# A change to a kernel

A Trainium2 kernel in Tile. Each change is traced through the code before it is run; then its result is given, and at the end why.

## The inputs

From the reference program:

~~~python
D_MODEL = 1024
BATCH = 1
SEQ = 1024
DEPTH = 1
EPS = 1e-6
POOL_WINDOWS = (2, 4, 8, 16)
N_POOL_GROUPS = len(POOL_WINDOWS)
POOL_WIDTH = D_MODEL // 2
POOL_GC = POOL_WIDTH // N_POOL_GROUPS
HEAD_DIM = 64
N_Q_HEADS = (D_MODEL // 2) // HEAD_DIM
N_KV_HEADS = 2
GROUP = N_Q_HEADS // N_KV_HEADS
ATTN_WIDTH = N_Q_HEADS * HEAD_DIM
KV_WIDTH = N_KV_HEADS * HEAD_DIM
WINDOW = 128
BLOCK = 128
NEG_INF = -1e30
ROPE_THETA = 500000.0
ROT_DIM = HEAD_DIM // 4
N_BRANCHES = 2
GATE_WIDTH = N_BRANCHES * D_MODEL
IN_SPLITS = (POOL_WIDTH, POOL_WIDTH + ATTN_WIDTH, POOL_WIDTH + ATTN_WIDTH + KV_WIDTH,
             POOL_WIDTH + ATTN_WIDTH + 2 * KV_WIDTH)
IN_WIDTH = POOL_WIDTH + ATTN_WIDTH + 2 * KV_WIDTH + GATE_WIDTH
D_FF = 4 * D_MODEL
kernel_name = "hybrid_pool_swa_sink_gated_block"
_drawn_inputs = setup_inputs
def setup_inputs(seed: int = 0) -> dict:
    key = jax.random.key(seed)
    ks = jax.random.split(key, 16)
    nrm = jax.random.normal
    f32 = jnp.float32
    def gain(k):
        return 1.0 + 0.1 * nrm(k, (DEPTH, D_MODEL), f32)
    return {
        "x": nrm(ks[0], (BATCH, SEQ, D_MODEL), f32),
        "g_mix_pre": gain(ks[1]),
        "w_in": nrm(ks[2], (DEPTH, D_MODEL, IN_WIDTH), f32) * D_MODEL ** -0.5,
        "b_in": 0.02 * nrm(ks[3], (DEPTH, IN_WIDTH), f32),
        "w_pool": nrm(ks[4], (DEPTH, N_POOL_GROUPS, POOL_GC, POOL_GC), f32) * POOL_GC ** -0.5,
        "pool_scale": 1.0 + 0.1 * nrm(ks[5], (DEPTH, POOL_WIDTH), f32),
        "attn_sinks": 0.5 * nrm(ks[6], (DEPTH, N_Q_HEADS), f32),
        "w_branch_pool": nrm(ks[7], (DEPTH, POOL_WIDTH, D_MODEL), f32) * POOL_WIDTH ** -0.5,
        "w_branch_attn": nrm(ks[8], (DEPTH, ATTN_WIDTH, D_MODEL), f32) * ATTN_WIDTH ** -0.5,
        "w_out": nrm(ks[9], (DEPTH, D_MODEL, D_MODEL), f32) * D_MODEL ** -0.5,
        "g_mix_post": gain(ks[10]),
        "g_mlp_pre": gain(ks[11]),
        "w_up": nrm(ks[12], (DEPTH, D_MODEL, D_FF), f32) * D_MODEL ** -0.5,
        "w_down": nrm(ks[13], (DEPTH, D_FF, D_MODEL), f32) * D_FF ** -0.5,
        "g_mlp_post": gain(ks[14]),
    }
def setup_inputs(seed=0):
    import zlib
    import numpy as np
    out = dict(_drawn_inputs(seed))
    spreads = {}
    factors = {'b_in': 3.3, 'attn_sinks': 8.0}
    for name, (base, spread) in spreads.items():
        noise = np.random.default_rng([zlib.crc32(name.encode()), seed]).standard_normal(out[name].shape)
        drawn = base * np.exp(spread * noise) if base else spread * noise
        out[name] = __import__('jax').numpy.asarray(drawn.astype(out[name].dtype))
    for name, factor in factors.items():
        out[name] = (out[name] * factor).astype(out[name].dtype)
    return out
~~~

## The kernel

This version passes the check below. Parts that the changes do not touch are left out, as marked.

~~~python
import numpy as np
from contextlib import ExitStack
import concourse.bass as bass
import concourse.tile as tile
from concourse import mybir
from concourse._compat import with_exitstack
F32 = mybir.dt.float32
F32R = mybir.dt.float32r
AF = mybir.ActivationFunctionType
ALU = mybir.AluOpType
AX = mybir.AxisListType
P = 128
S = 1024
D = 1024
NT = S // P
NK = D // P
EPS = 1e-6
NEG = -1e30
WINDOWS = (2, 4, 8, 16)
NH = 8
HD = 64
ROT = 16
THETA = 500000.0
F = 4096
NF = F // P
HEAD_ORDER = (0, 4, 1, 5, 2, 6, 3, 7)
PASSES = ((0, 0), (0, 1), (1, 0))
C_ID = 0
C_MASK = C_ID + P
C_COS = C_MASK + 2 * P
C_SIN = C_COS + NT * 8
C_CNT = C_SIN + NT * 8
C_N = C_CNT + 16
V_G = 0
V_BU = V_G + 8
V_BG = V_BU + 4
V_PS = V_BG + 16
V_ONE = V_PS + 4
V_N = V_ONE + 1
@with_exitstack
def block_kernel(ctx: ExitStack, tc, xt, x, consts, vecs, sinks, b_qkv, g_post, g_mlp, g_mlp_post,
                 w_qkv, w_u, w_g, w_pool, w_bp, w_ba, w_o, w_up, w_dn, x1_dram, spill, wbp_dram, f_dram, out):
    nc = tc.nc
    act, dve, pool, pe = nc.scalar, nc.vector, nc.gpsimd, nc.tensor
    cp = ctx.enter_context(tc.tile_pool(name="cp", bufs=1))
    bcp = ctx.enter_context(tc.tile_pool(name="bcp", bufs=2))
    st = ctx.enter_context(tc.tile_pool(name="st", bufs=3))
    wp = ctx.enter_context(tc.tile_pool(name="wp", bufs=6))
# ... lines 49 to 55 stand in the diff
        return f"{s}_{cnt[0]}"
    def stage(shape):
        return st.tile([P] + shape, F32, tag="st", name=nm("st"))
    def wslot(shape):
        return wp.tile([P] + shape, F32R, tag="wh", name=nm("wh"))
    yp_pool = tc.tile_pool(name="yy", bufs=4, side="right")
    yy = yp_pool.__enter__()
    ga_ = ctx.enter_context(tc.tile_pool(name="ga", bufs=6))
    ap_pool = tc.tile_pool(name="ap", bufs=1)
    ap_ = ap_pool.__enter__()
    def at(tag, bufs, shape, dt=F32):
        return ap_.tile([P] + shape, dt, tag=tag, name=nm(tag), bufs=bufs)
    def bank(tag, shape=None):
        return psum["pool"].tile([P] + (shape or [512]), F32, tag=tag, name=nm(tag), bufs=psum["bufs"][tag])
    def small(n=8, tag="sm"):
        return sp.tile([P, n], F32, tag=tag, name=nm(tag))
    def flat(t):
        return t.rearrange("p a b -> p (a b)")
    def f32(ap):
        return ap.bitcast(F32)
    def split(hi, lo, src, eng=dve, first=None):
        if first is None:
            act.copy(hi, src)
        else:
            first.tensor_copy(hi, src)
        eng.tensor_tensor(lo, src, f32(hi), ALU.subtract)
    def rsqrt(out_r, sums, n):
        s = small()
        act.activation(s[:, :n], sums, AF.Sqrt, scale=1.0 / D, bias=eps)
        ms = small()
        dve.tensor_scalar(ms[:, :n], sums, 1.0 / D, EPS, ALU.mult, ALU.add)
        r = small()
        dve.reciprocal(r[:, :n], s[:, :n])
        t = small()
        if n == 1:
            dve.scalar_tensor_tensor(t[:, :1], r[:, :1], r[:, :1], ms[:, :1], ALU.mult, ALU.mult)
        else:
            dve.tensor_tensor(t[:, :n], r[:, :n], r[:, :n], ALU.mult)
            dve.tensor_tensor(t[:, :n], t[:, :n], ms[:, :n], ALU.mult)
        dve.tensor_scalar(t[:, :n], t[:, :n], -0.5, 1.5, ALU.mult, ALU.add)
        dve.tensor_tensor(out_r, r[:, :n], t[:, :n], ALU.mult)
    ROOT_D = D ** -0.5
    def rsqrt_sum(out_r, a, b, n=1):
        s = small()
        ms = small()
        if n == 1:
            act.activation(s[:, :1], a, AF.Sqrt, bias=b)
            dve.tensor_tensor(ms[:, :1], a, b, ALU.add)
        else:
            dve.tensor_tensor(ms[:, :n], a, b, ALU.add)
            act.activation(s[:, :n], ms[:, :n], AF.Sqrt)
        r = small()
        dve.reciprocal(r[:, :n], s[:, :n])
        t = small()
        if n == 1:
            dve.scalar_tensor_tensor(t[:, :1], r[:, :1], r[:, :1], ms[:, :1], ALU.mult, ALU.mult)
        else:
            dve.tensor_tensor(t[:, :n], r[:, :n], r[:, :n], ALU.mult)
            dve.tensor_tensor(t[:, :n], t[:, :n], ms[:, :n], ALU.mult)
        dve.tensor_scalar(t[:, :n], t[:, :n], -0.5, 1.5, ALU.mult, ALU.add)
        dve.tensor_tensor(out_r, r[:, :n], t[:, :n], ALU.mult)
    cst = cp.tile([P, C_N], F32, name="cst")
    vec = cp.tile([P, V_N], F32, name="vec")
    snk = cp.tile([P, NH], F32, name="snk")
    nsnk = cp.tile([P, NH], F32, name="nsnk")
    r1 = cp.tile([P, NT], F32, name="r1")
# ... lines 122 to 143 left out
    def mm_q(n, k, bq):
        for j, (xh, h) in enumerate(PASSES):
# ... lines 146 to 149 left out
    def mm_kv(n, k, joint=False):
        for j, (xh, h) in enumerate(PASSES):
# ... lines 152 to 160 left out
    def scaled(t, xs, gk, th, a, b):
        src = xs[:, th * 512 + a:th * 512 + b]
# ... lines 163 to 166 left out
    def square_row(n):
        t = at(*(("qkv", 3) if n % 2 == 0 else ("s4", 4)), [S])
        nc.sync.dma_start(t, x[n])
        act.activation(t, t, AF.Square, accum_out=ssq[:, n:n + 1])
    for k in range(NK):
        xs = at("s4", 4, [S])
# ... lines 173 to 194 left out
        kv = wkv[-1]
# ... lines 196 to 202 left out
        split(kv[:, 0, k % 2, :], kv[:, 1, k % 2, :], ws[:, 512:])
# ... lines 204 to 216 left out
    for n in range(3, NT):
# ... lines 218 to 222 left out
    khi = at("khi", 1, [S], F32R)
    klo = at("klo", 1, [S], F32R)
# ... lines 225 to 227 left out
    def tf_of(n):
        if n not in tfs:
            tfs[n] = flat(yy.tile([P, 2, 512], F32, tag="y", name=nm("tf"))) if n in (2, 3, 7) else at("qkv", 3, [1024])
# ... lines 231 to 235 left out
    def rotate(n):
        tf = tf_of(n)
        t = tf[:, :768].rearrange("p (h d) -> p h d", d=HD)
# ... lines 239 to 249 left out
    def split_v(src, tag, bufs):
        t = at(tag, bufs, [6, HD], F32R)
        pool.memset(f32(t[:, ::5, :]), 0.0)
        split(t[:, 1::3, :], t[:, 2:4, :], src, pool, pool)
        return flat(t)
    def post_qkv(n):
        tf = tfs.pop(n)
        t = tf[:, :768].rearrange("p (h d) -> p h d", d=HD)
# ... lines 258 to 266 left out
        vf = at("vf", 3, [2, HD])
# ... lines 268 to 270 left out
        if n:
            dv = at("df", 1, [2, HD])
            pool.tensor_tensor(dv, vf, vfs.pop(n - 1), ALU.subtract)
            dvs[n] = split_v(dv, "dv", 3)
    scores = {}
    SCALE = HD ** -0.5
# ... lines 277 to 281 left out
    def score(n, g):
        qt = qts[n]
        k0 = max(n - 1, 0) * P
        nk = 2 * P if n else P
        if g == 0:
            scores[n] = at("s8", 3, [2, 4, P])
        s4 = scores[n][:, :, 2 * g:2 * g + 2, :]
        sb = bank("sc", [2, 2, 256])
        for i in range(2):
            m = 2 * g + i
            for j, (qx, kx) in enumerate(((0, klo), (1, khi), (0, khi))):
                for kv in range(2):
                    r = slice(kv * HD, (kv + 1) * HD)
                    pe.matmul(sb[:, kv, i, :nk], qt[r, qx, m * P:(m + 1) * P], kx[r, k0:k0 + nk],
                              start=j == 0, stop=j == 2)
        act.copy(s4, sb[:, :, :, nk - P:nk])
        prev[n, g] = s4, sb[:, :, :, :P] if n else wide(neg)
    prev, soft = {}, {}
    def score_prev(n, g):
        s4, other = prev.pop((n, g))
        dve.copy_predicated(s4, wide(from_prev), other)
    def softmax_max(n):
        s8 = scores[n].rearrange("p a b k -> p (a b) k")
        nmx, es, den = (sp.tile([P, NH], F32, tag=t, name=nm(t)) for t in ("nmx", "es", "den"))
        dve.tensor_reduce(nmx, s8, AX.X, ALU.max)
        dve.scalar_tensor_tensor(nmx, nmx, -SCALE, nsnk, ALU.mult, ALU.min)
        dve.tensor_tensor(es, snk, nmx, ALU.add)
        soft[n] = s8, nmx, es, den
    def softmax_exp(n, heads):
        s8, nmx, es, den = soft[n]
        if heads[0] == 0:
            act.activation(es, es, AF.Exp)
        for h in heads:
            act.activation(s8[:, h], s8[:, h], AF.Exp, scale=SCALE, bias=nmx[:, h:h + 1], accum_out=den[:, h:h + 1])
    def softmax_scale(n):
        s8, nmx, es, den = soft.pop(n)
        dve.tensor_tensor(den, den, es, ALU.add)
        dve.reciprocal(den, den)
        dve.tensor_tensor(s8, s8, den.unsqueeze(2).broadcast_to([P, NH, P]), ALU.mult)
    probs = {}
    def attend_t(n):
        s8 = scores.pop(n)
        pt = [at("s4", 4, [NH, P], F32R) for _ in range(2)]
        bs = bank("sc", [2, 4, P])
        for kv in range(2):
            for m in range(4):
                pe.transpose(bs[:, kv, m], s8[:, kv, m], ident)
        split(*(flat(t) for t in pt), bs.rearrange("p a b k -> p (a b k)"))
        probs[n] = pt, None
    def attend_own(n):
        if n:
            pt = probs[n][0]
            pc = [at("s4", 4, [NH, P], F32R) for _ in range(2)]
            for t, s in zip(pc, pt):
                dve.tensor_tensor(t, f32(s), own_t.unsqueeze(1).broadcast_to([P, NH, P]), ALU.mult)
            probs[n] = pt, pc
    WINDOW = ((HD, 0), (3 * HD, 4 * HD))
    def attend_v(n):
        pt, pc = probs.pop(n)
        yt = yy.tile([P, 2, 512], F32, tag="y", name=nm("yt"))
        vp = ((vs[n - 1], pt), (dvs[n], pc)) if n else ((vs[0], pt),)
        yb = bank("sc", [2, 512])
        mms = [(kv, v, p, ph) for v, p in vp for ph in range(2) for kv in range(2)]
        for j, (kv, v, p, ph) in enumerate(mms):
            c = WINDOW[kv][ph]
# ... lines 347 to 354 stand in the diff
        nc.sync.dma_start(row.rearrange("(n p) -> p n", p=P), r1)
        nc.sync.dma_start(rb, row.unsqueeze(0).broadcast_to([P, S]))
    def load_w(src, shape):
        ws = stage(shape)
        nc.sync.dma_start(ws, src)
        hi, lo = wslot(shape), wslot(shape)
        split(hi, lo, ws)
        return hi, lo
    def mm_fm(bs, whi, wlo, rhs, nk):
        for k in range(nk):
            for th in range(2):
                for hl in range(2):
                    pe.matmul(bs[th], whi[:, k, :], rhs(k, hl, th), start=k == 0 and hl == 0, stop=False)
            for th in range(2):
                pe.matmul(bs[th], wlo[:, k, :], rhs(k, 0, th), start=False, stop=k == nk - 1)
    def xr(k, hl, th):
        return xs_[k][th][:, hl, :]
    OPERAND = {1: "B11", 2: "B21", 3: "B22", 4: "T4", 5: "T1", 6: "T2", 7: "T3"}
    class Pairs:
        def __init__(self, src, big, result, close_first, close0, close1, close_third):
            self.src, self.big, self.result = src, big, result
            self.close_first, self.close0, self.close1 = close_first, close0, close1
            self.close_third = close_third
            self.chain, self.fifth, self.f1 = {}, {}, {}
            self.X = {n: [None] * 4 for n in OPERAND.values()}
            self.raw, self.w, self.sums, self.f0, self.b1 = {}, {}, {}, {}, {}
        def load(self, f, t=None):
            t = stage([NK, P]) if t is None else t
            nc.sync.dma_start(t, self.src[f])
            self.raw[f] = t
        def operand(self, p, i):
            r0, r1_ = self.raw[2 * p], self.raw.get(2 * p + 1)
            if i in (5, 6, 3):
                if p not in self.sums:
                    self.sums[p] = ga_.tile([P, 2, 4, P], F32, tag="ga", name=nm("ws"))
                    dve.tensor_tensor(self.sums[p][:, 0], r1_[:, :4], r1_[:, 4:], ALU.add)
                src, s2 = self.sums[p][:, 0], self.sums[p][:, 1]
                if i == 6:
                    dve.tensor_tensor(s2, src, r0[:, :4], ALU.subtract)
                    src = s2
                elif i == 3:
                    src = r0[:, 4:]
                    dve.tensor_tensor(src, src, s2, ALU.subtract)
            elif i == 7:
                src = r0[:, :4]
                dve.tensor_tensor(src, r0[:, :4], r1_[:, :4], ALU.subtract)
            else:
                src = r0[:, :4] if i == 1 else r0[:, 4:] if i == 2 else r1_[:, 4:]
            t = self.big([2, 4, P]) if i in (5, 6, 7) and p else wslot([2, 4, P])
            split(t[:, 0], t[:, 1], src)
            self.w[p, i] = t[:, 0], t[:, 1]
        def both(self, p, i, j, src, tile_):
            hi, lo = tile_([2, 4, P]), tile_([2, 4, P])
            split(hi, lo, src)
            self.w[p, i], self.w[p, j] = (hi[:, 0], lo[:, 0]), (hi[:, 1], lo[:, 1])
        def sums56(self, p):
            r0, r1_ = self.raw[2 * p], self.raw[2 * p + 1]
            t = self.sums[p] = ga_.tile([P, 2, 4, P], F32, tag="ga", name=nm("ws"))
            dve.tensor_tensor(t[:, 0], r1_[:, :4], r1_[:, 4:], ALU.add)
            dve.tensor_tensor(t[:, 1], t[:, 0], r0[:, :4], ALU.subtract)
        def sums37(self, p):
            r0, r1_ = self.raw[2 * p], self.raw[2 * p + 1]
            dve.tensor_tensor(r0[:, 4:], r0[:, 4:], self.sums[p][:, 1], ALU.subtract)
            dve.tensor_tensor(r0[:, :4], r0[:, :4], r1_[:, :4], ALU.subtract)
        def split56(self, p, tile_):
            self.both(p, 5, 6, self.sums.pop(p), tile_)
# ... lines 421 to 426 left out
        def mm(self, b, p, i, kts=range(4), after=False):
            w, xo = self.w[p, i], self.X[OPERAND[i]]
            for kt in kts:
                for j, (wh, xh) in enumerate(PASSES):
# ... lines 431 to 441 left out
        def start(self, p, b, src=None):
# ... lines 443 to 457 left out
        def m4(self, p):
            b = self.chain.pop(p)
            self.mm(b, p, 4, after=True)
            self.close_third(2 * p + 1, self.f1.pop(p), b)
        def m3(self, p):
            f0, b = self.f0.pop(p), self.fifth.pop(p)
# ... lines 464 to 467 left out
        def m2(self, p):
            b = self.b1.pop(p)
            self.mm(b, p, 2, after=True)
            self.close_first(self.f0[p][:, :512], b)
        def rest(self, p, f1, b6, b7, b5, done=(), then=None, b4=None):
            f0 = self.f0.pop(p)
# ... lines 474 to 500 left out
    def flush(todo):
        while todo:
            todo.pop(0)()
    def ar(shape):
        return ga_.tile([P] + shape, F32R, tag="ga", name=nm("ar"))
    def half(p, i):
        if i == 1:
            gt.f0[p] = ga_.tile([P, S], F32, tag="ga", name=nm("f0"))
        f, b = gt.f0[p], bank("mm")
        for kt in range(4):
            gt.mm(b, p, i, (kt,))
            if kt == 1:
                for th in range(2):
                    if hurry[0]:
                        due[th].append(lambda th=th: flush(between[th]))
                    else:
                        flush(between[th])
            yield 3 * 0.227
        act.copy(f[:, 512:] if i == 1 else f[:, :512], b)
        if i == 2:
            nc.sync.dma_start(f_spill(p), gt.f0.pop(p))
    def load_wb(gi):
        ws = stage([D])
        nc.sync.dma_start(ws, w_bp[gi])
        def parts():
            hi, lo = wb[gi] = wslot([D]), wslot([D])
            sc = vec[:, V_PS + gi:V_PS + gi + 1]
            act.activation(hi, ws, AF.Identity, scale=sc)
            dve.scalar_tensor_tensor(lo, ws, sc, f32(hi), ALU.mult, ALU.subtract)
        (lazy if gi > 1 else between[0]).append(parts)
    def wb_mm(gi):
        whi, wlo = wb[gi]
        t = ga_.tile([P, D], F32, tag="ga", name=nm("wt"))
        bs = [bank("mm") for _ in range(2)]
        for dj, b in enumerate(bs):
            if dj:
                yield 3 * 0.227
            for j, (ph, w) in enumerate(((0, whi), (1, whi), (0, wlo))):
                pe.matmul(b, wpts[0][:, ph, gi, :], w[:, dj * 512:(dj + 1) * 512], start=j == 0, stop=j == 2)
        for dj, b in enumerate(bs):
            act.copy(t[:, dj * 512:(dj + 1) * 512], b)
        nc.sync.dma_start(wbp_dram[:, :, gi, :].rearrange("m c n -> c m n"), t.rearrange("c (m n) -> c m n", n=P))
        yield 3 * 0.227
    wpts = []
    spilled = (8, 9, 0, 1, 2, 3, 4, 5)
    def f_spill(p):
        return u_dram[2 * p - 16] if p > 7 else z_dram[2 * p]
    def others():
        for n in range(4, NT):
            bq[n] = bank("mm")
            for k in range(NK):
                mm_q(n, k, bq[n])
                if n == NT - 1 and k == 3:
                    flush(between[0])
                    flush(between[1])
                if k == NK - 1:
                    pre_q(n)
                yield 3 * 0.227
            if n == 5:
                gt.load(2 * spilled[0])
                between[0].append(lambda: gt.operand(spilled[0], 1))
            bkv[n] = bank("mm", [1, 256])
            for k in range(NK):
                mm_kv(n, k)
                if k == NK - 1:
                    pre_kv(n)
                    rotate(n)
                yield 3 * 0.12
        gt.load(2 * spilled[1])
        steps = [(p, i) for p in spilled + (6, 7) for i in (1, 2)]
        for j, (p, i) in enumerate(steps[:16]):
            if j == 0:
                between[0].append(lambda: gt.operand(*steps[1]))
                between[0].append(lambda: gt.operand(*steps[2]))
            between[0].append(lambda j=j: gt.operand(*steps[j + 3]))
            if i == 1:
                gt.load(2 * steps[j + 4][0])
            gi = 3 - j // 4
            if j in (0, 4, 9, 13):
                load_wb(gi)
            yield from half(p, i)
            if j % 4 == 3:
                flush(lazy)
                yield from wb_mm(gi)
    stream = others()
    owed = [0.0]
    def fill(t):
        owed[0] += t
        while owed[0] > 0:
            c = next(stream, None)
            if c is None:
                owed[0] = 0.0
                return
            owed[0] -= c
    chains = {}
# ... lines 596 to 613 stand in the diff
        nc.sync.dma_start(u, u_dram[gi])
    def pool_diff(gi):
        w, (src, step), u = WINDOWS[gi], chains.pop(gi), pool_raw[gi]
        dve.scalar_tensor_tensor(u[:, w - 1:], src[:, w - 1:], 1.0 / w, u[:, w - 1:], ALU.mult, ALU.subtract)
        dve.tensor_tensor(src[:, :w - 1], src[:, :w - 1], cst[:, C_CNT:C_CNT + w - 1], ALU.mult)
        dve.tensor_tensor(u[:, :w - 1], src[:, :w - 1], u[:, :w - 1], ALU.subtract)
    def pool_split(gi):
        ysp[gi] = [flat(yp_tile([2, 512])) for _ in range(2)]
        split(*ysp[gi], pool_raw.pop(gi))
    def gate_first(f, b):
        act.copy(f, b)
    def gate_close(m, f):
        gate_finish(m, f)
    def gate_finish(m, f):
        dve.tensor_tensor(f, f, rb, ALU.mult)
        if m >= 16:
            chains[m - 16] = f, 0
        else:
            gate_sigmoid(m, f)
    def gate_sigmoid(m, f):
        act.activation(f, f, AF.Sigmoid, bias=vec[:, V_BG + m:V_BG + m + 1])
        nc.scalar.dma_start(z_dram[m], f)
    def gate_close_third(m, f, b):
        act.copy(f[:, :512], b)
        gate_close(m, f)
    def gate_result():
        return flat(yy.tile([P, 2, 512], F32, tag="y", name=nm("z")))
    gt = Pairs([w_g[i] for i in range(16)] + [w_u[i] for i in range(4)], ar, gate_result, gate_first, gate_close,
               gate_close, gate_close_third)
    raw_x = {}
    def load_x(kt, place):
        for k in (kt, 4 + kt):
            t = place()
            nc.sync.dma_start(t, xt[k])
            raw_x.setdefault(kt, []).append(t)
    def scale_gate(kt):
        a = raw_x[kt][0]
        act.activation(a, a, AF.Identity, scale=vec[:, V_G + kt:V_G + kt + 1])
    def sum_gate(kt):
        gb = vec[:, V_G + 4 + kt:V_G + 5 + kt]
        a0, a1, b0, b1 = (t[:, th * 512:(th + 1) * 512] for t in raw_x[kt] for th in range(2))
        dve.tensor_tensor(a0, a1, a0, ALU.subtract)
        dve.scalar_tensor_tensor(a1, b1, gb, a1, ALU.mult, ALU.subtract)
        dve.scalar_tensor_tensor(b1, b1, gb, a0, ALU.mult, ALU.subtract)
        dve.scalar_tensor_tensor(b0, b0, gb, b1, ALU.mult, ALU.subtract)
    def split_gate(kt, place):
        for names, src in zip((("T1", "T3"), ("T4", "T2")), raw_x.pop(kt)):
            hi, lo = place(), place()
            split(flat(hi), flat(lo), src)
            for i, n in enumerate(names):
                gt.X[n][kt] = hi[:, i, :], lo[:, i, :]
    for kt in range(4):
        for n, (k, th) in (("B11", (kt, 0)), ("B21", (4 + kt, 0)), ("B22", (4 + kt, 1))):
            gt.X[n][kt] = xs_[k][th]
    LOW, HIGH = range(4), range(4, 8)
    with tc.manual_schedule(engines={mybir.EngineType.PE, mybir.EngineType.DVE, mybir.EngineType.Activation}):
        rsqrt(r1, ssq[:, :NT], NT)
        make_rb()
        act.activation(warm, r1[:, :1], AF.Exp)
        for n in range(4):
            pre_kv(n)
        pre_q(0)
# ... lines 676 to 685 left out
        score_all(0)
        score_prev(0, 0)
        score_prev(0, 1)
        softmax_max(0)
        fill(1.7)
        post_qkv(1)
        fill(0.7)
        softmax_exp(0, range(3))
        fill(2.5)
        score_all(1)
        softmax_exp(0, range(3, 8))
        score_prev(1, 0)
        score_prev(1, 1)
        fill(0.7)
        softmax_scale(0)
        post_qkv(2)
        softmax_max(1)
        wps = stage([4, P])
        nc.sync.dma_start(wps, w_pool)
        wpt = yy.tile([P, 2, 4, P], F32R, tag="y", name="wpt")
        split(wpt[:, 0], wpt[:, 1], wps)
        wpts.append(wpt)
        fill(3.7)
        for n in range(NT):
            attend_t(n)
            attend_own(n)
            flush(due[0])
            if n + 1 < NT:
                early = 1.0 if n > 2 else 0.0
                softmax_exp(n + 1, range(4))
                fill(early)
                softmax_exp(n + 1, range(4, 8))
                softmax_scale(n + 1)
                flush(lazy)
                fill((5.0 if n == 1 else 4.4) - early)
                hurry[0] = True
                fill(1.4)
                hurry[0] = False
            else:
                fill(4.0)
                split_gate(0, lambda: xp.tile([P, 2, 512], F32R, tag="x", name=nm("T")))
            if n == 6:
                scale_gate(0)
                sum_gate(0)
            attend_v(n)
            flush(due[0])
            flush(due[1])
            hurry[0] = n < NT - 3
            fill(1.2 if n < NT - 1 else 0.0)
            hurry[0] = False
            if n + 2 < NT:
                score_all(n + 2)
                score_prev(n + 2, 0)
                score_prev(n + 2, 1)
            flush(due[1])
            fill({5: 2.0, 6: 2.6, 7: 0.0}.get(n, 0.6))
            if n + 3 < NT:
                post_qkv(n + 3)
            if n == 4:
                load_x(0, lambda: at("qkv", 3, [S]))
                gt.load(16, at("qkv", 3, [NK, P]))
            if n == 6:
# ... lines 748 to 753 stand in the diff
        flush(between[0])
# ... lines 755 to 760 stand in the diff
                                                reuse_waits="tile"))
    psum["bufs"] = {"at": 4, "mm": 4}
    gp_pool = tc.tile_pool(name="gp", bufs=17, reuse_waits="tile")
    gp = gp_pool.__enter__()
    def g32(shape):
        return gp.tile([P] + shape, F32, tag="g", name=nm("g"))
    def gr(shape):
        return gp.tile([P] + shape, F32R, tag="g", name=nm("gr"))
    def g_place():
        return g32([S])
    def load_f0(p):
        f = gt.f0[p] = ga_.tile([P, S], F32, tag="ga", name=nm("f0")) if 1 <= p <= 7 else g32([S])
        nc.sync.dma_start(f, f_spill(p))
        if p not in (6, 7):
            nc.gpsimd.dma_start(f[:, :512], f_spill(p)[:, 512:], accum_op=ALU.add)
    def xp_tile(shape):
        return xp.tile([P] + shape, F32R, tag="x", name=nm("wx"))
    def load_pair_of(p):
        gt.load(2 * p)
        gt.load(2 * p + 1, xp.tile([P, NK, P], F32, tag="x", name=nm("r1")) if p < 6 and p % 2 == 0 else g32([NK, P]))
    with tc.manual_schedule(engines={mybir.EngineType.PE, mybir.EngineType.DVE, mybir.EngineType.Activation,
                                     mybir.EngineType.SP}):
        gt.load(19, g32([NK, P]))
        load_x(1, lambda: flat(yy.tile([P, 2, 512], F32, tag="y", name=nm("xr"))))
        load_x(2, g_place)
        gt.m1(6, bank("mm"), ga_.tile([P, S], F32, tag="ga", name=nm("f0")))
        gt.split37(8, wslot)
        gt.m1(7, bank("mm"), ga_.tile([P, S], F32, tag="ga", name=nm("f0")))
        gt.split56(8, wslot)
        gt.sums56(9)
        gt.sums37(9)
        for p in (6, 7):
            gt.m2(p)
            nc.sync.dma_start(f_spill(p), gt.f0.pop(p))
            if p == 6:
                gt.split37(9, ar)
        gt.split56(9, ar)
        gt.operand(8, 4)
        scale_gate(1)
        held = g32([2, 512])
        b3 = {p: bank("at") for p in (8, 9)}
        gt.mm(b3[8], 8, 3)
        sum_gate(1)
        act.copy(held[:, 0, :], b3[8])
        gt.operand(9, 4)
        gt.mm(b3[9], 9, 3)
        act.copy(held[:, 1, :], b3[9])
        split_gate(1, lambda: gr([2, 512]))
        load_x(3, lambda: flat(yy.tile([P, 2, 512], F32, tag="y", name=nm("xr"))))
        scale_gate(2)
        act.activation(warm, r1[:, :1], AF.Sigmoid)
        late_banks = {(p, i): bank(t) for p, i, t in ((8, 6, "mm"), (8, 7, "mm"), (8, 5, "at"), (8, 4, "at"),
                                                      (9, 6, "mm"), (9, 7, "mm"), (9, 5, "at"), (9, 4, "at"))}
        load_f0(8)
        load_f0(9)
        for kt in range(4):
            for (p, i), b in late_banks.items():
                gt.mm(b, p, i, (kt,))
            if kt < 2:
                sum_gate(kt + 2)
                split_gate(kt + 2, lambda: gr([2, 512]))
            if kt == 0:
                scale_gate(3)
                load_pair_of(0)
                load_f0(0)
            if kt == 1:
                gt.sums56(0)
                gt.sums37(0)
                gt.split56(0, xp_tile)
                gt.split37(0, xp_tile)
    f1s = {}
    def early_sums(p):
        f1 = f1s[p] = gate_result()
        u2, v7 = gt.f0[p][:, 512:], f1[:, :512]
        b6, b7, b5, b4 = (late_banks[p, i] for i in (6, 7, 5, 4))
        dve.tensor_tensor(u2, u2, b6, ALU.add)
        if p == 8:
            gt.start(0, bank("mm"))
        dve.tensor_tensor(v7, u2, b7, ALU.add)
        dve.tensor_tensor(f1[:, 512:], v7, b5, ALU.add)
        dve.tensor_tensor(u2, u2, b5, ALU.add)
        dve.tensor_tensor(v7, v7, b4, ALU.add)
    def early_third(p):
        f0 = gt.f0[p]
        dve.tensor_tensor(f0[:, 512:], f0[:, 512:], held[:, p - 8, :], ALU.add)
        gate_close(2 * p, gt.f0.pop(p))
    asp = [[None, None], [None, None]]
# ... lines 848 to 859 stand in the diff
        asp[th][kh] = (hi, lo)
    def attn_lo(th, kh):
        hi, lo = asp[th][kh]
        dve.tensor_tensor(lo, f32(lo), f32(hi), ALU.subtract)
    ORDER = ((0, 0), (1, 0), (0, 1), (1, 1))
    STARTS, STEPS = {1: 1, 2: 3, 3: 0, 4: 2}, {2: (1,), 3: (1, 3), 4: (3, 0), 5: (3, 2), 6: (3, 2)}
    ysp = {}
    MANUAL = {mybir.EngineType.PE, mybir.EngineType.DVE, mybir.EngineType.Activation,
              mybir.EngineType.Pool}
    V, U = slice(512, 1024), slice(0, 512)
    with tc.manual_schedule(engines=MANUAL):
        load_f0(1)
        load_pair_of(1)
        early_sums(8)
        gt.sums56(1)
        gt.sums37(1)
        gt.mm(gt.chain[0], 0, 6, after=True)
        act.copy(gt.f0[0][:, V], gt.chain[0])
        gt.split56(1, xp_tile)
        gt.m5(0, bank("at"))
        early_sums(9)
        gt.operand(0, 4)
        gt.start(1, bank("mm"))
        gt.mm(gt.chain[0], 0, 7, after=True)
        gt.split37(1, wslot)
        gate_finish(17, f1s.pop(8))
        for p in range(1, 7):
            load_f0(p + 1)
            load_pair_of(p + 1)
            if p == 6:
                for o in ORDER:
                    attn_load(*o)
            chain_steps(STEPS.get(p, ()))
            b, c, e = gt.chain[p - 1], gt.chain[p], gt.fifth.pop(p - 1)
            f0, f1 = gt.f0.pop(p - 1), gate_result()
            act.copy(f1[:, V], b)
            dve.tensor_tensor(f1[:, V], f1[:, V], e, ALU.add)
            gt.mm(c, p, 6, after=True)
            gt.sums56(p + 1)
            gt.sums37(p + 1)
            act.copy(gt.f0[p][:, V], c)
            if p in STARTS:
                chain_start(STARTS[p])
            gt.split56(p + 1, xp_tile if p < 6 else ar)
            gt.mm(b, p - 1, 4, after=True)
            act.copy(f1[:, U], b)
            dve.tensor_tensor(f1, f1, rb, ALU.mult)
            gt.operand(p, 4)
            gt.mm(e, p - 1, 3, after=True)
            if p < 6:
                gt.start(p + 1, bank("mm"))
            dve.tensor_tensor(f0[:, V], f0[:, V], e, ALU.add)
            gate_sigmoid(2 * p - 1, f1)
            dve.tensor_tensor(f0, f0, rb, ALU.mult)
            gt.split37(p + 1, wslot)
            gate_sigmoid(2 * p - 2, f0)
            gt.m5(p, bank("at"))
            gt.mm(c, p, 7, after=True)
            if p == 1:
                gate_finish(19, f1s.pop(9))
            if p in (2, 3):
                early_third(p + 6)
    def gate_load(m):
        t = g32([S])
        nc.sync.dma_start(t, z_dram[m])
# ... lines 925 to 932 left out
    def ba_split(m):
        ba_w[m] = wslot([4, P]), wslot([4, P])
        split(*ba_w[m], ba_raw.pop(m))
    def ba_mul(m):
        z = ba_gate.pop(m)
        for th, b in enumerate(ba_bs.pop(m)):
            sl = slice(th * 512, (th + 1) * 512)
            dve.tensor_tensor(z[:, sl], z[:, sl], b, ALU.mult)
        za.append(z)
    with tc.manual_schedule(engines=MANUAL):
        c, e, f0 = gt.chain.pop(6), gt.fifth.pop(6), gt.f0.pop(6)
        f1, g0, g1 = gate_result(), gt.f0.pop(7), gate_result()
# ... lines 945 to 950 left out
        gt.mm(c, 6, 4, after=True)
# ... lines 952 to 955 left out
        gt.mm(e, 6, 3, after=True)
# ... lines 957 to 971 left out
        gt.mm(b7, 7, 4, after=True)
# ... lines 973 to 977 left out
        gt.mm(b5, 7, 3, after=True)
# ... lines 979 to 985 left out
        for m in range(8):
# ... lines 987 to 989 left out
            mm_fm(ba_bs[m], *ba_w[m], lambda k, hl, th: asp[th][k // 2][hl][:, k % 2, :], 4)
# ... lines 991 to 1012 left out
        act.activation(dst, src, AF.Identity, scale=-1.0)
# ... lines 1014 to 1036 left out
    def wo_split(name, c, src, tile_):
        hi, lo = tile_(name + "h"), tile_(name + "l")
        split(hi, lo, flat(src))
# ... lines 1040 to 1047 left out
    def wo_add(t, name, c):
        h, j = {"B11": (0, 0), "B12": (0, 1), "B21": (1, 0), "B22": (1, 1)}[name]
        nc.gpsimd.dma_start(t, wo_rows(c, h, j), accum_op=ALU.add)
    def wo_early(name):
        return yy.tile([P, D], F32R, tag="y", name=nm(name))
# ... lines 1053 to 1059 left out
    def bp_split(m):
        w_of[m] = wslot([4, P]), wslot([4, P])
        split(*w_of[m], wraw_of.pop(m))
    def bp_mul(m):
        zp = gate_of.pop(m)
        for th in range(2):
            sl = slice(th * 512, (th + 1) * 512)
            dve.tensor_tensor(zp[:, sl], zp[:, sl], bs_of[m][th], ALU.mult)
# ... lines 1068 to 1070 left out
    with tc.manual_schedule(engines=MANUAL):
# ... lines 1072 to 1078 left out
        for m in range(8):
# ... lines 1080 to 1084 left out
            mm_fm(bs_of[m], *w_of[m], lambda k, hl, th: ysp[k][hl][:, th * 512:(th + 1) * 512], 4)
# ... lines 1086 to 1116 left out
    def halves(t):
        return t[:, :512], t[:, 512:]
    hs = [None] * NT
    ct, sq2 = [None] * NT, [None] * NT
    def wo_mm(bs, a, w, after=False):
        for t in range(4):
            for k in range(4):
                for j, (ah, wh) in enumerate(PASSES):
# ... lines 1125 to 1127 left out
    osq = sp.tile([P, 2, NT], F32, tag="osq", name="osq", bufs=1)
    nsq = sp.tile([P, NT], F32, tag="nsq", name="nsq", bufs=1)
    orr = sp.tile([P, NT], F32, tag="orr", name="orr", bufs=1)
    ort = sp.tile([P, 7, NT], F32, tag="ort", name="ort", bufs=1)
# ... lines 1132 to 1147 left out
    def load_res(n):
        xres[n] = g32([D])
# ... lines 1150 to 1152 left out
    def out_add(n):
        dve.scalar_tensor_tensor(ct[n], xres.pop(n), r1[:, n:n + 1], ct[n], ALU.mult, ALU.add)
# ... lines 1155 to 1157 left out
    def tr_block(th, k):
        b = bank("at", [4, P])
        for i in range(4):
            pe.transpose(b[:, i, :], hs[4 * th + i][:, k * P:(k + 1) * P], ident)
        return flat(b)
    def build_first(kt, h):
        if h == 0:
            raw[kt] = g32([2, 512])
# ... lines 1166 to 1189 left out
    def both_splits(n1, n2, kt, src):
        hi, lo = (yy.tile([P, 2, 512], F32R, tag="y", name=nm(n1)) if kt == 0 else
                  fp.tile([P, 2, 512], F32R, tag="T", name=nm(n1)) for _ in range(2))
        split(flat(hi), flat(lo), flat(src))
        for i, n in enumerate((n1, n2)):
# ... lines 1195 to 1200 left out
    def up_close0(m, f):
        act.activation(f[:, 512:], f[:, 512:], AF.Relu)
        act.activation(f, f, AF.Square)
        def store():
            g = f_odd.pop(m + 1)
            t = g32([2, 512])
            s4 = (g32([S]) if m < 2 * NF0 else bcp.tile([P, S], F32, tag="bc", name=nm("s4")))[:, :512]
# ... lines 1208 to 1218 left out
    def flush():
        while stores:
            stores.pop()()
# ... lines 1222 to 1234 left out
    up = Pairs(w_up, up_big, lambda: g32([S]), up_close_first, up_close0, up_close1, up_close_third)
    X = up.X
    with tc.manual_schedule(engines=MANUAL):
# ... lines 1238 to 1283 left out
        for t in wo_mm(bm, "S2", "Q2"):
            u = ct[4 + t]
            dve.tensor_tensor(u[:, :512], u[:, :512], bm[t], ALU.subtract)
            nc.gpsimd.dma_start(u[:, 512:], u[:, :512], accum_op=ALU.add)
# ... lines 1288 to 1360 left out
    def m1_late(p):
        up.m1(p, bank("mm"), bcp.tile([P, S], F32, tag="bc", name=nm("f0")) if p < 6 else None)
# ... lines 1363 to 1417 left out
    def load_pair(p):
        up.load(2 * p)
        up.load(2 * p + 1, g32([NK, P]))
    load_pair(1)
    up.rest(0, ga_.tile([P, S], F32, tag="ga", name="f1_first"), b6, b7, bank("at"), done=(6, 7),
            b4=bank("mm"))
    for p in range(1, NP):
# ... lines 1425 to 1428 left out
        if p == NP - 1:
            for s_, (ft, wt) in ((0, (stage([2, 512]), stage([2, 512]))), (1, (stage([2, 512]), g32([2, 512]))),
                                 (2, (g32([2, 512]), g32([2, 512])))):
# ... lines 1432 to 1457 left out
        stores.pop(0)()
        if last:
            up.rest(p, g32([S]), b6, bank("mm"), bank("at"), done=(6,))
            stores.pop(0)()
# ... lines 1462 to 1465 left out
        up.m7(p, g32([S]))
# ... lines 1467 to 1479 left out
    sq = sp.tile([P, 2, NT], F32, tag="fsq", name="fsq", bufs=1)
    rr = sp.tile([P, NT], F32, tag="frr", name="frr", bufs=1)
# ... lines 1482 to 1528 left out
    def down_mm(i, s_, bs, after, order, last=(NS - 1, 1)):
        for s2, k2, t in order:
            fo, wo_ = opers[i, s2]
            for j, (fh, wh) in enumerate(PASSES):
# ... lines 1533 to 1543 left out
    def read_x1(n, t):
        nc.sync.dma_start(flat(t), x1_dram[n])
        with tc.issue_after(squared[-1].ins):
            act.activation(flat(t), flat(t), AF.Identity, scale=ort[:, 4, n:n + 1])
# ... lines 1548 to 1550 left out
    def square_x1(n):
        t = flat(raw_tile())
# ... lines 1553 to 1562 left out
    def fin_out(n, hv):
        if n not in xf:
            read_x1(n, stage([2, 512]))
        for dj in (1, 0):
            o = xf[n][:, dj, :]
            dve.scalar_tensor_tensor(o, hv[dj][n % 4], rr[:, n:n + 1], o, ALU.mult, ALU.add)
            (nc.scalar if dj and n == NT - 1 else nc.sync).dma_start(out[n][:, dj * 512:(dj + 1) * 512], o)
    def last_tile(i, n, b, order):
# ... lines 1571 to 1573 left out
        for h, o in ((0, b[:, :256]), (1, b2)):
            c = slice(h * 256, (h + 1) * 256)
            for s2, k2, _ in order:
                fo, wo_ = opers[i, s2]
                for j, (fh, wh) in enumerate(PASSES):
# ... lines 1579 to 1594 left out
        xo = flat(xf[n])
# ... lines 1596 to 1609 left out
    for j, (i, s_) in enumerate(steps):
# ... lines 1611 to 1666 left out
            scaled_eps()
        if i == 7:
            add_eps(slice(4, NT), 1)
            for n in range(4, NT):
                load_x1(n)
        if i == 6:
            add_eps(slice(0, 4), 1)
            rsqrt_sum(rr[:, 0:4], sq[:, 0, 0:4], sq[:, 1, 0:4], 4)
    rpool.__exit__(None, None, None)
def _layout(inputs):
    a = {k: np.asarray(v) for k, v in inputs.items()}
    f = np.float32
    c = np.ascontiguousarray
    w_in, b_in = a["w_in"][0], a["b_in"][0]
    q = w_in[:, 512:1024].reshape(D, NH, HD)[:, HEAD_ORDER, :].reshape(D, 512)
    bq = b_in[512:1024].reshape(NH, HD)[list(HEAD_ORDER)].reshape(512)
    def fm(w, nm_):
        kk = w.shape[0] // P
        return c(w.reshape(kk, P, nm_, P).transpose(2, 1, 0, 3))
    x = a["x"][0]
    consts = np.zeros((P, C_N), f)
    consts[:, C_ID:C_ID + P] = np.eye(P, dtype=f)
    consts[:, C_MASK:C_MASK + P] = np.triu(np.ones((P, P), f), 1)
    consts[:, C_MASK + P:C_MASK + 2 * P] = np.triu(np.ones((P, P), f))
    inv = f(THETA) ** (-np.arange(0, ROT, 2, dtype=f) / f(ROT))
    ang = np.arange(S, dtype=f)[:, None] * inv[None, :].astype(f)
    for col, t in ((C_COS, np.cos(ang)), (C_SIN, np.sin(ang))):
        consts[:, col:col + NT * 8] = t.reshape(NT, P, 8).transpose(1, 0, 2).reshape(P, NT * 8)
    consts[:, C_CNT:C_CNT + 16] = (f(1.0) / np.arange(1, 17, dtype=f))[None, :]
    vecs = np.concatenate([
        a["g_mix_pre"][0].reshape(8, P).T,
        b_in[:512].reshape(4, P).T,
        b_in[1280:].reshape(16, P).T,
        a["pool_scale"][0].reshape(4, P).T,
        np.ones((P, 1), f),
    ], axis=1)
    return [
        ("xt", c(x.T).reshape(NK, P, S)),
        ("x", x.reshape(NT, P, D)),
        ("consts", consts),
        ("vecs", c(vecs)),
        ("sinks", c(a["attn_sinks"][0])),
        ("b_qkv", c(np.concatenate([bq, b_in[1024:1280]]))),
        ("g_post", a["g_mix_post"][0]),
        ("g_mlp", a["g_mlp_pre"][0]),
        ("g_mlp_post", a["g_mlp_post"][0]),
        ("w_qkv", c(np.concatenate([q, w_in[:, 1024:1280]], axis=1)).reshape(NK, P, 768)),
        ("w_u", fm(w_in[:, :512], 4)),
        ("w_g", fm(w_in[:, 1280:], 16)),
        ("w_pool", c(a["w_pool"][0].transpose(2, 0, 1))),
        ("w_bp", a["w_branch_pool"][0].reshape(4, P, D)),
        ("w_ba", fm(a["w_branch_attn"][0].reshape(NH, HD, D)[list(HEAD_ORDER)].reshape(512, D), 8)),
        ("w_o", a["w_out"][0].reshape(NK, P, D)),
        ("w_up", fm(a["w_up"][0], NF)),
        ("w_dn", a["w_down"][0].reshape(NF, P, D)),
    ]
def kernel(**inputs):
    import concourse.bacc as bacc
    from concourse.bass_utils import run_bass_kernel_spmd
    nc = bacc.Bacc("TRN2", target_bir_lowering=False, num_devices=1, dynamic_dma_scratch_size=1024)
    arrays, args = {}, []
    for name, arr in _layout(inputs):
# ... lines 1729 to 1735 stand in the diff
    with tile.TileContext(nc) as tc:
        block_kernel(tc, *args, x1, spill, wbp, fd, out)
    r = run_bass_kernel_spmd(nc, [arrays], core_ids=[0])
    return r.results[0]["out_0_dram"].reshape(1, S, D)
~~~

## The check

Each version is built for the chip and then run in the instruction-level simulator with its race detector on. The run must end, and the outputs must be finite and agree with the reference within bounds. A version can fail by a data race, a semaphore race, a deadlock, NaN or inf, wrong values, a read of memory that it has not written, or a refusal by the build. The simulator fills memory that was never written with NaN and refuses most reads of bytes that still belong to an earlier tile. Tile gives a tile its slot at its first write; tiles of one tag take their slots in the order in which the code first writes them, while other ready work may be reordered; a deadlock over slots is found when the kernel is built.

## Change 1, to the kernel above

~~~diff
--- before.py
+++ after.py
@@ -49,7 +49,7 @@
     sp = ctx.enter_context(tc.tile_pool(name="sp", bufs=3))
     psa_pool = tc.tile_pool(name="psa", bufs=1, space=bass.MemoryType.PSUM)
     psum = {"pool": psa_pool.__enter__(), "bufs": {"sc": 2, "mm": 4}}
-    z_dram, y_dram, u_dram, s_dram = (spill[i:j] for i, j in ((0, 16), (16, 24), (24, 28), (28, 32)))
+    z_dram, y_dram, u_dram = (spill[i:j] for i, j in ((0, 16), (16, 20), (20, 24)))
     cnt = [0]
     def nm(s):
         cnt[0] += 1
@@ -347,8 +347,17 @@
             pe.matmul(yb[:, kv], v[:, c:c + P], p[ph][:, 4 * kv:4 * kv + 4].rearrange("p i q -> p (i q)"),
                       start=j < 2, stop=j >= len(mms) - 2)
         act.copy(flat(yt), flat(yb))
-        nc.sync.dma_start(y_dram[:, :, n * P:(n + 1) * P].rearrange("c p q -> p c q"),
-                          flat(yt).rearrange("p (c q) -> p c q", q=P))
+        for kv in range(2):
+            attend_store(nc.sync, n, yt, kv, kv)
+        halves[n] = yt
+    halves = {}
+    def attend_store(q, n, yt, kv, h, **how):
+        q.dma_start(y_dram[:, kv * HD:(kv + 1) * HD, n * P:(n + 1) * P].rearrange("m p q -> p m q"),
+                    yt[h * HD:(h + 1) * HD, kv, :].rearrange("p (m q) -> p m q", q=P), **how)
+    def attend_sum(n):
+        yt = halves.pop(n)
+        for kv in range(2):
+            attend_store(nc.gpsimd, n, yt, kv, 1 - kv, accum_op=ALU.add)
     rb = bcp.tile([P, 1024], F32, tag="bc", name="rb_all")
     def make_rb():
         row = z_dram[0][0]
@@ -596,18 +605,15 @@
     def chain_start(gi):
         f = chains[gi][0]
         act.activation(f, f, AF.Identity, bias=vec[:, V_BU + gi:V_BU + gi + 1])
-        nc.scalar.dma_start(u_dram[gi], f)
+        nc.sync.dma_start(u_dram[gi], f)
         chains[gi] = f, 1
     def chain_steps(gis):
         for gi in gis:
             f, step = chains[gi]
-            if step > 1:
-                nc.gpsimd.dma_start(s_dram[gi], f)
-        for gi in gis:
-            f, step = chains[gi]
-            src = (u_dram if step == 1 else s_dram)[gi]
-            nc.gpsimd.dma_start(f[:, step:], src[:, :S - step], accum_op=ALU.add)
-            chains[gi] = f, 2 * step
+            t = gate_result()
+            dve.tensor_tensor(t[:, step:], f[:, step:], f[:, :S - step], ALU.add)
+            dve.tensor_copy(t[:, :step], f[:, :step])
+            chains[gi] = t, 2 * step
     pool_raw = {}
     def pool_load(gi):
         u = pool_raw[gi] = yy.tile([P, S], F32, tag="y", name=nm("d"))
@@ -748,6 +754,8 @@
                 gt.load(17, yy.tile([P, NK, P], F32, tag="y", name="r17"))
             if n + 2 < NT:
                 softmax_max(n + 2)
+            if n:
+                attend_sum(n - 1)
         gt.sums56(8)
         gt.sums37(8)
         fill(1e3)
@@ -755,6 +763,7 @@
         flush(between[1])
         gt.operand(7, 2)
         gt.load(18)
+        attend_sum(NT - 1)
     ap_pool.__exit__(None, None, None)
     psa_pool.__exit__(None, None, None)
     psum["pool"] = ctx.enter_context(tc.tile_pool(name="ps", bufs=4, space=bass.MemoryType.PSUM,
@@ -848,12 +857,7 @@
     attn_raw = {}
     def attn_load(th, kh):
         t = attn_raw[th, kh] = xp.tile([P, 2, 512], F32R, tag="x", name=nm("yalo"))
-        for i, q in enumerate((nc.sync, nc.gpsimd)):
-            for kv in range(2):
-                src = y_dram[4 * kv + 2 * kh:4 * kv + 2 * kh + 2, :, th * 512:(th + 1) * 512]
-                r = (kv + i) % 2 * HD
-                q.dma_start(f32(t)[kv * HD:(kv + 1) * HD], src[:, r:r + HD].rearrange("m p q -> p m q"),
-                            **({"accum_op": ALU.add} if i else {}))
+        nc.sync.dma_start(f32(t), y_dram[2 * kh:2 * kh + 2, :, th * 512:(th + 1) * 512].rearrange("m p q -> p m q"))
     def attn_hi(th, kh):
         hi, lo = xp.tile([P, 2, 512], F32R, tag="x", name=nm("yahi")), attn_raw[th, kh]
         act.copy(hi, f32(lo))
@@ -1729,7 +1733,7 @@
         arrays[f"in_{name}_dram"] = np.ascontiguousarray(arr)
         args.append(nc.dram_tensor(f"in_{name}_dram", arr.shape, F32, kind="ExternalInput").ap())
     x1 = nc.dram_tensor("x1_dram", (NT, P, D), F32, kind="Internal").ap()
-    spill = nc.dram_tensor("spill_dram", (32, P, S), F32, kind="Internal").ap()
+    spill = nc.dram_tensor("spill_dram", (24, P, S), F32, kind="Internal").ap()
     wbp = nc.dram_tensor("wbp_dram", (8, P, 4, P), F32, kind="Internal").ap()
     fd = nc.dram_tensor("f_dram", (NF // 2, P, 7, 512), F32, kind="Internal").ap()
     out = nc.dram_tensor("out_0_dram", (NT, P, D), F32, kind="ExternalOutput").ap()
~~~

### Trace

1. Hunks in order.
- Spill split: `y_dram` shrinks to 4 planes (16:20), `u_dram` moves to 20:24, `s_dram` goes.
- `attend_v`: two half stores on `nc.sync`; `yt` (pool `yy`, tag "y", bufs 4) is kept in `halves[n]`; `attend_sum` adds the other halves by two accumulate DMAs on gpsimd.
- `chain_start`: the store to `u_dram[gi]` moves to `nc.sync`.
- `chain_steps`: the in-place DMA adds are replaced by DVE ops into a new "y" tile from `gate_result()`.
- Attention loop: `attend_sum(n - 1)` at the end of trip n; `attend_sum(7)` after the loop.
- `attn_load`: one DMA of [P,2,512] into an `xp` tile.
- `spill_dram` becomes (24,P,S).

2. DRAM ranges. 16+4+4 = 24 planes. `f_spill(8)`, `f_spill(9)` give `u_dram[0]`, `u_dram[2]`, planes 20 and 22, in range and clear of `y_dram`. `attn_load` with kh=1 reads `y_dram[2:4]`, the last two planes.

3. Values of the attention sum. The old store put `flat(yt)` column block c = 4kv+m into `y_dram[c]`. The old load gave `t[kv*64+j, m]` = row `kv*64+j` (i=0) plus row `(1-kv)*64+j` (i=1) of plane 4kv+2kh+m. The new store writes `y_dram[m, kv*64+j]` = `yt[kv*64+j, kv, m]`, and `attend_sum` adds `yt[(1-kv)*64+j, kv, m]`. The sum is identical. Shapes: destination [64,4,128], source [64,512] viewed as [64,4,128]. The Trainium skill, "DMA: Bandwidth & Descriptors", ties accumulation to GpSimd and requires it to wait on an earlier DMA to the same bytes; both name the same `y_dram` slice, so Tile has the dependency, and `attn_load` at p=6 follows all eight sums.

4. The name `halves`. It is a dict first, then rebound by `def halves(t)` after left-out lines 1086–1116. All `attend_v`/`attend_sum` calls are traced before that, so the rebinding harms nothing.

5. "y" slots during attention: does the longer life of `yt` overflow 4? `yt(n)` now lives to the end of trip n+1. `wpt` is live until the last `wb_mm`. `tf` tiles are "y" for n in (2,3,7); tf(2) is consumed before the loop, tf(3) in trip 0, tf(7) by `post_qkv(7)` in trip 4.
- Trip 0: wpt, tf3, yt0.
- Trip 4: wpt, tf7, yt3, yt4 = 4, full but sufficient; if tf7 is first written in trip 3, that trip holds wpt, yt2, yt3, tf7 = 4.
- Trip 6: wpt, yt5, yt6, r17 = 4.
- Trip 7: wpt, r17, yt6, yt7 = 4.
The reads in `attend_sum` depend only on `yt` and its stores, and the manual schedule there names PE, DVE and Activation only, so Pool is not pinned. This section fits.

6. Values of the chain. Old: `f[:, step:] += copy[:, :S-step]`. New: `t[:, step:] = f[:, step:] + f[:, :S-step]`, `t[:, :step] = f[:, :step]`. All 1024 columns are written; inputs are fp32 SBUF from partition 0, legal on DVE. Step counts: gi=1 at p=2,3 (window 4); gi=3 at p=3,4,5,6 (16); gi=0 at p=4 (2); gi=2 at p=5,6 gives two of three, the third lying in left-out lines. The arithmetic is preserved.

7. Where each chain starts. `chains[1]` is `f1s.pop(8)` and `chains[3]` is `f1s.pop(9)`, both "y" tiles (call them A8, A9) from `early_sums`. `chains[0]` and `chains[2]` come from `early_third`, `gt.f0[8]`, `gt.f0[9]`, which `load_f0` takes from `g32` since p > 7: tag "g". In the old code the chains held exactly two "y" slots throughout, plus each trip's `f1`. In the new code chains 0 and 2 migrate into "y" at their first step, and each step needs source and destination at once. Can four slots hold that?

8. Running the loop `for p in range(1, 7)`, with `MANUAL` fixing DVE order. F(k) is the trip's `f1`, written by `act.copy(f1[:, V], b)` and freed by the store in `gate_sigmoid(2p-1, f1)`.
- p=1: A8, A9, F0 = 3. `chain_start(1)`.
- p=2: step gi=1 writes C1a: A8, A9, C1a, F0 draining = 4; A8 then frees (its `u_dram[1]` store waits only on the Identity). F1 takes a slot. `chain_start(3)`.
- p=3: C1b from C1a: C1a, A9, C1b, F1 draining = 4; C1a frees. C3a from A9; A9 frees. Held: C1b, C3a; F2. `chain_start(0)`.
- p=4: C3b from C3a; C3a frees. C0a from a "g" tile. Held: C1b, C3b, C0a; F3 takes the fourth once F2 has drained. `chain_start(2)`.
- p=5: step gi=3 needs C3c: it takes F3's slot after that store, which depends on trip 4 work only. C3b frees. Step gi=2 writes C2a from a "g" tile. Held: C1b, C0a, C3c, C2a = 4.
- Still p=5: `gate_result()` for F4 is a fifth tile, first written by `act.copy(f1[:, V], b)`.

9. Who frees a slot for F4?
- C1b and C0a are finished chains; their next readers are the DVE ops of `pool_diff`. The loop body is printed in full and calls no `pool_diff`, so these come after the loop. `pool_diff` needs `pool_load`'s "y" tile `u`, written later than F4 in tag order.
- C3c is next read by the p=6 step, which writes C3d, a "y" tile first written after F4 and therefore unable to get a slot before it.
- C2a is likewise read only by the p=6 step writing C2b.
Each of the four releases thus needs an instruction that itself needs F4 or a later "y" tile. Reordering of other ready work cannot break this, since the first-write order within the tag is fixed. The cycle is closed at p=5.

10. Check of the pool size: `tc.tile_pool(name="yy", bufs=4, side="right")`, and `gate_result` passes no `bufs`. The old count at p=5 was A8, A9, F3, F4 = 4, consistent with the passing code. The diff does not alter `bufs`.

11. Remaining places. The `nc.sync` store in `chain_start` overwrites `u_dram[0]` and `u_dram[2]` after `load_f0(8)`/`load_f0(9)` read them; the stored tile is the one those loads filled, so the data dependency orders them. The removed gpsimd DMAs carried only waits for the in-place update, which is gone. No PSUM tile or manual semaphore changes. SBUF totals are unchanged.

12. Weighing. The layout, values and attention-phase slot count hold up. The "y" tag needs five live tiles at p=5 with four slots, and no printed line releases one before F4's first write. This arises on every schedule and is met at build time, before any simulated access, so it ranks above any possible race on the new accumulate DMAs. The forecast is a deadlock over "y" slots found when the kernel is built.

Verdict before the run: it deadlocks (chance of passing: 4 in 100).

### Result

The version deadlocked.

~~~text
DeadlockException: Deadlock detected!
Tile st_499_3099 (needed by I-3100, InstDMACopy from kernel.py::936) is waiting for a slot of tag 'st' of pool 'st' (bufs=3); all of that tag's slots are held by st_458_2810, st_472_2913, st_497_3095.
Tile z_462_2820 (needed by I-2821, InstTensorCopy from kernel.py::899) is waiting for a slot of tag 'y' of pool 'yy' (bufs=4); all of that tag's slots are held by z_432_2601, z_447_2712, z_460_2814, z_461_2817.
If the tiles on a line above must be live at the same time, raise bufs= for their tag or give some of them another tag.
  line 1740, in kernel: with tile.TileContext(nc) as tc:
~~~

## Trying a fix

Step 9 found it: z_462_2820 is F4, the act.copy at line 899; z_460 and z_461 are C3c and C2a, z_432 and z_447 likely C1b and C0a. The st_499 line is only queued behind. Chains 0 and 2 must leave "y" for tag "g", their old home.

~~~diff
--- before.py
+++ after.py
@@ -611,5 +611,5 @@
         for gi in gis:
             f, step = chains[gi]
-            t = gate_result()
+            t = gate_result() if gi % 2 else g32([S])
             dve.tensor_tensor(t[:, step:], f[:, step:], f[:, :S - step], ALU.add)
             dve.tensor_copy(t[:, :step], f[:, :step])
~~~

Chains 1 and 3 then keep two "y" slots; a step's new tile or f1 uses the others, so F4 fits. Tag "g" peaks at 17 of 17 in trips 5 and 6: twelve operand tiles, two raw tiles, two chain tiles and one new result. The remaining risk is the third step of chain 2 in left-out lines, possibly behind gate loads, or a fault that the deadlock hid in the accumulate stores. Chance of passing: 77 in 100.

The patched version passed the check.

The run confirms that the deadlock is gone and that "g" holds the chain tiles, the left-out third step of chain 2 included; it does not measure the peak of 17. The patched version was not run on a chip. The patch cures the fault for the check: steps stay on DVE, and it gives up spare room in "g". Copying each result back into `f` through a short-lived tile is another place to mend, untried.

## Why change 1 failed

The rule comes from the message: tiles of one tag that must be live at the same time cannot outnumber its `bufs`. Before the change, the DMA steps added in place, so no step needed a new tile: chains 1 and 3 held two "y" slots and chains 0 and 2 stayed in "g", which left "y" two slots for the trips' `f1` tiles.

On a chip. The build stops while the instructions are being ordered, so no program exists and nothing reaches a chip.

The trace in hindsight. The forecast was right, by the real cause. Steps 8 and 9 decided it and hold.

Step 5 rested on an open point, when tf7 is first written; the patched version's pass, with the same attention code, settles for the check that four slots suffice there. Step 6 assumed that chain 2's third step lies in left-out lines. Step 9 inferred the position of `pool_diff` from its absence in the printed loop. The pass also closes, for the check, the ordering of the accumulate DMAs in step 3. The trace did not foresee the 'st' line.

To carry over. When an in-place update becomes an out-of-place one into a new tile, count the live tiles of the destination's tag trip by trip against `bufs`. Include data that used to stay in another tag, and results whose reader comes after the loop.
